# A change to a kernel

A Trainium2 kernel in raw Bass. Each change is traced through the code before it is run; then its result is given, and at the end why.

## The inputs

From the reference program:

~~~python
D_MODEL = 2048
BATCH = 1
SEQ = 1024
DEPTH = 1
CHUNK = 64
N_MEM = 256
EPS = 1e-6
ROPE_THETA = 10000.0
A_HEADS = 16
A_KV_HEADS = 2
A_GROUP = A_HEADS // A_KV_HEADS
A_HEAD_DIM = 64
A_WINDOW = 128
A_WIN_CHUNKS = A_WINDOW // CHUNK
A_WIDTH = A_HEADS * A_HEAD_DIM
B_HEADS = 4
B_NOPE = 128
B_ROPE = 64
B_V = 128
B_Q_RANK = 512
B_KV_RANK = 256
B_WIDTH = B_HEADS * B_V
Q_BLOCK = 128
M_HEADS = 4
M_HEAD_DIM = 128
M_WIDTH = M_HEADS * M_HEAD_DIM
MIX_WIDTH = A_WIDTH + B_WIDTH + M_WIDTH
IN_SPLITS = (A_WIDTH, A_KV_HEADS * A_HEAD_DIM, A_KV_HEADS * A_HEAD_DIM, A_WIDTH,
             B_Q_RANK, B_KV_RANK, B_ROPE, B_WIDTH,
             M_WIDTH, M_WIDTH)
IN_WIDTH = sum(IN_SPLITS)
kernel_name = 'hybrid_swa_mla_memxattn_gated_layer'
_drawn_inputs = setup_inputs
def setup_inputs(seed: int = 0) -> dict:
    key = jax.random.key(seed)
    ks = jax.random.split(key, 24)
    def nrm(k, shape, scale):
        return jax.random.normal(k, shape, dtype=jnp.float32) * scale
    def gain(k, shape):
        return 1.0 + 0.02 * jax.random.normal(k, shape, dtype=jnp.float32)
    x = nrm(ks[0], (BATCH, SEQ, D_MODEL), 1.0)
    mem = nrm(ks[1], (BATCH, N_MEM, D_MODEL), 1.0)
    offset = jax.random.randint(ks[2], (BATCH, 1), 0, 16, dtype=jnp.int32) * CHUNK
    positions = (offset + jnp.arange(SEQ, dtype=jnp.int32)[None, :]).astype(jnp.int32)
    return {
        'x': x,
        'mem': mem,
        'positions': positions,
        'g_in': gain(ks[3], (DEPTH, D_MODEL)),
        'w_in': nrm(ks[4], (DEPTH, D_MODEL, IN_WIDTH), D_MODEL ** -0.5),
        'a_g_q': gain(ks[5], (DEPTH, A_HEAD_DIM)),
        'a_g_k': gain(ks[6], (DEPTH, A_HEAD_DIM)),
        'a_sinks': nrm(ks[7], (DEPTH, A_HEADS), 0.5),
        'b_g_cq': gain(ks[8], (DEPTH, B_Q_RANK)),
        'b_w_q_up': nrm(ks[9], (DEPTH, B_Q_RANK, B_HEADS * (B_NOPE + B_ROPE)), B_Q_RANK ** -0.5),
        'b_g_ckv': gain(ks[10], (DEPTH, B_KV_RANK)),
        'b_w_kv_up': nrm(ks[11], (DEPTH, B_KV_RANK, B_HEADS * (B_NOPE + B_V)), B_KV_RANK ** -0.5),
        'b_g_q_nope': gain(ks[12], (DEPTH, B_NOPE)),
        'b_g_q_rope': gain(ks[13], (DEPTH, B_ROPE)),
        'b_g_k_nope': gain(ks[14], (DEPTH, B_NOPE)),
        'b_g_k_rope': gain(ks[15], (DEPTH, B_ROPE)),
        'm_g_mem': gain(ks[16], (DEPTH, D_MODEL)),
        'm_w_kv': nrm(ks[17], (DEPTH, D_MODEL, 2 * M_WIDTH), D_MODEL ** -0.5),
        'm_g_q': gain(ks[18], (DEPTH, M_HEAD_DIM)),
        'm_g_k': gain(ks[19], (DEPTH, M_HEAD_DIM)),
        'w_o': nrm(ks[20], (DEPTH, MIX_WIDTH, D_MODEL), MIX_WIDTH ** -0.5),
    }
def setup_inputs(seed=0):
    import zlib
    import numpy as np
    out = dict(_drawn_inputs(seed))
    spreads = {}
    factors = {'g_in': 8.0,
     'a_g_q': 8.0,
     'a_g_k': 8.0,
     'a_sinks': 8.0,
     'b_g_cq': 8.0,
     'b_g_ckv': 8.0,
     'b_g_q_nope': 8.0,
     'b_g_q_rope': 8.0,
     'b_g_k_nope': 8.0,
     'b_g_k_rope': 8.0,
     'm_g_mem': 8.0,
     'm_g_q': 8.0,
     'm_g_k': 8.0}
    for name, (base, spread) in spreads.items():
        noise = np.random.default_rng([zlib.crc32(name.encode()), seed]).standard_normal(out[name].shape)
        drawn = base * np.exp(spread * noise) if base else spread * noise
        out[name] = __import__('jax').numpy.asarray(drawn.astype(out[name].dtype))
    for name, factor in factors.items():
        out[name] = (out[name] * factor).astype(out[name].dtype)
    return out
~~~

## The kernel

This version passes the check below. Parts that the changes do not touch are left out, as marked.

~~~python
from contextlib import ExitStack
import concourse.bass as bass
import numpy as np
from concourse import mybir
F32 = mybir.dt.float32
F32R = mybir.dt.float32r
I32 = mybir.dt.int32
ALU = mybir.AluOpType
ACT = mybir.ActivationFunctionType
X = mybir.AxisListType.X
P = 128
D = 2048
SEQ = 1024
KT = D // P
TT = SEQ // P
HALF = 512
NMEM = 256
CHUNK = 64
NCHUNK = SEQ // CHUNK
AH, AKV, AD = 16, 2, 64
AJ = AH // AKV
BH, BN, BR, BV = 4, 128, 64, 128
BQR, BKVR = 512, 256
MH, MD = 4, 128
EPS = 1e-6
# ... lines 26 to 31 left out
ROUND = 1.5 * 2.0 ** 23
_C1 = 6.28125
_C2 = float(np.round((TWO_PI - _C1) * 2.0 ** 20) / 2.0 ** 20)
TWO_PI_PARTS = (_C1, _C2, TWO_PI - _C1 - _C2)
G_KV, G_CQ, G_AQ0, G_AQ1, G_MQ, G_GATE0 = 0, 1, 2, 3, 4, 5
# ... lines 37 to 44 stand in the diff
SPLIT = 2
def wait(e, sem, value):
    if isinstance(value, int) and value <= 0:
        return
    e.wait_ge(sem, value)
class Steps:
    def __init__(self, engine, sem):
        self.engine, self.sem, self.n = engine, sem, 0
    def did(self, ins):
        ins.then_inc(self.sem, 1)
        self.n = self.n + 1
    def settle(self):
        self.engine.wait_ge(self.sem, self.n)
def pipelined(engine, n, body, steps=(), tail=2):
    before = [s.n for s in steps]
    body(0)
    per = [s.n - b for s, b in zip(steps, before)]
    with engine.Fori(1, n - tail) as i:
        for s, b, k in zip(steps, before, per):
            s.n = i * k + b
        body(i)
    for last in range(n - tail, n):
# ... lines 67 to 72 stand in the diff
    with ExitStack() as ctx:
        def sem(name):
            return ctx.enter_context(nc.semaphore(name))
        top = [(nc.sbuf_base + 31) // 32 * 32]
        def region(size):
# ... lines 78 to 81 left out
        def at(name, shape, dt, offset):
            return nc.alloc_sbuf_tensor_at(name, shape, dt, offset=offset)
        R0, R1 = region(KT * SEQ * 4), region(KT * SEQ * 4)
        WRAW = region(RAW * 4096)
        WHI, WLO = region(SPLIT * 4096), region(SPLIT * 4096)
        RS, RT = region(16384), region(16384)
        def small(name, shape, dt=F32):
            size = int(np.prod(shape[1:])) * 4
            return at(name, shape, dt, region((size + 31) // 32 * 32))
# ... lines 91 to 96 left out
                return t
            return place
        h_hi = at("h_hi", [P, KT, SEQ], F32R, R0)
        h_lo = at("h_lo", [P, KT, SEQ], F32R, R1)
        x_raw = at("x_raw", [P, KT, SEQ], F32, R1)
# ... lines 102 to 111 stand in the diff
        kr_t = at("kr_t", [P, TT, 1, 32], F32, R0 + 46080)
        mixed = at("mixed", [P, KT, SEQ], F32, R1)
# ... lines 114 to 119 stand in the diff
        knT = at("knT", [P, BH, SEQ], F32, R0 + 16384)
        vB = at("vB", [P, TT, BH * BV], F32, R0 + 32768)
        qrT = at("qrT", [P, BH // 2, SEQ], F32, R0 + 49152)
        krT = at("krT", [P, 2, SEQ], F32, R0 + 57344)
        ident = small("ident", [P, P])
        cos = small("cos", [P, TT, 32])
        sin = small("sin", [P, TT, 32])
        tab_at = top[0]
# ... lines 128 to 133 left out
        ms_col = small("ms_col", [P, 2])
        cols = small("cols", [P, 2 * KT + 2])
        g_x, g_mem = cols[:, 0:KT], cols[:, KT:2 * KT]
        g_qn, g_kn = cols[:, 2 * KT:2 * KT + 1], cols[:, 2 * KT + 1:2 * KT + 2]
        row_names = (("a_g_q", AD), ("a_g_k", AD), ("b_g_cq", BQR), ("b_g_ckv", BKVR), ("b_g_q_rope", BR),
                     ("b_g_k_rope", BR), ("m_g_q", MD), ("m_g_k", MD), ("invf", 32))
        row_gains = small("row_gains", [P, sum(n for _, n in row_names)])
# ... lines 141 to 146 stand in the diff
        mhalf = small("mhalf", [P, 1])
        kmT = at("kmT", [P, MH, NMEM], F32, rs_row_at)
        vM = at("vM", [P, 2, MH * MD], F32, tab_at)
        ss = small("ss", [P, 64])
        rr = small("rr", [P, 64])
# ... lines 152 to 184 left out
        ps = ctx.enter_context(nc.psum_tensor("ps", [P, 8, HALF], F32))
        def scratch(name, shape):
            return nc.dram_tensor(name, shape, F32, kind="Internal").ap()
# ... lines 188 to 192 left out
        km_s = scratch("km_s", [NMEM, HALF])
        vm_s = scratch("vm_s", [NMEM, HALF])
        row_s = scratch("row_s", [3, SEQ])
        w_loaded = [sem(f"w_loaded{i}") for i in range(RAW)]
        hi_ready, lo_ready, w_used = sem("hi_ready"), sem("lo_ready"), sem("w_used")
        x0_loaded = [sem(f"x0_loaded{i}") for i in range(2)]
        x_loaded = [sem(f"x_loaded{i}") for i in range(KT // 2)]
        h_hi_ready, h_lo_ready = sem("h_hi_ready"), sem("h_lo_ready")
        sq_ready, sq_used, sum_ready = sem("sq_ready"), sem("sq_used"), sem("sum_ready")
        row_stored, col_loaded, col_ready = sem("row_stored"), sem("col_loaded"), sem("col_ready")
        rs_stored, rs_row_loaded = sem("rs_stored"), sem("rs_row_loaded")
        consts_loaded, pool_consts = sem("consts_loaded"), sem("pool_consts")
        angles_ready, trig_ready = sem("angles_ready"), sem("trig_ready")
        acc_done, acc_free, mem_done, mem_free = sem("acc_done"), sem("acc_free"), sem("mem_done"), sem("mem_free")
        t_square, t_ready = sem("t_square"), sem("t_ready")
# ... lines 208 to 216 stand in the diff
        u_loaded = [sem(f"u_loaded{i}") for i in range(2)]
        u_turned, u_chi, u_clo, u_up_q, u_up, u_sq = (
            sem("u_turned"), sem("u_chi"), sem("u_clo"), sem("u_up_q"), sem("u_up"), sem("u_sq"))
        u_q_out, u_kv_out = sem("u_q_out"), sem("u_kv_out")
# ... lines 221 to 231 left out
        A, B, M = Attention("a"), Attention("b"), Attention("m")
# ... lines 233 to 237 left out
        N_CONSTS = 4
        block = ctx.enter_context(nc.Block())
        NTOK = G_MEM0
        POST_MEM = NTOK
        NPOST = NTOK + 2
# ... lines 243 to 249 stand in the diff
            def load_w(n, slot, first=False):
                if not first:
                    sp.wait_ge(hi_ready, n - (RAW - 1))
                    sp.wait_ge(lo_ready, n - (RAW - 1))
                sp.dma_start(w_raw[:, slot, :], io["w"][n]).then_inc(w_loaded[slot], 16)
            def load_x(k2):
                sp.dma_start(x_raw[:, 2 * k2:2 * k2 + 2, :],
                             io["xT"][2 * k2:2 * k2 + 2].rearrange("k p s -> p k s")).then_inc(x_loaded[k2], 16)
            load_w(0, 0, first=True)
            for k in range(2):
                sp.dma_start(x_raw[:, k, :], io["xT"][k]).then_inc(x0_loaded[k], 16)
# ... lines 261 to 266 left out
            with sp.Fori(1, mid // RAW) as i:
                for s in range(RAW):
                    load_w(i * RAW + s, s)
            n = mid
# ... lines 271 to 277 stand in the diff
                sp.dma_start(u_in[:, t % 2, 0:BQR], cq_s[t * P:(t + 1) * P, :]).then_inc(u_loaded[t % 2], 16)
                sp.dma_start(u_in[:, t % 2, BQR:], kv_s[t * P:(t + 1) * P, 256:]).then_inc(u_loaded[t % 2], 16)
            sp.wait_ge(w_used, CH_OUT)
            sp.wait_ge(t_stored, 16 * NPOST)
            sp.dma_start(a_kn[:], kv_s[:, 0:P].rearrange("(t p) n -> p t n", p=P)).then_inc(kn_loaded, 16)
            sp.dma_start(c_km[:], km_s.rearrange("(t p) n -> p t n", p=P)).then_inc(km_loaded, 16)
            aq = aq_s.rearrange("s a n -> s (a n)")
            def load_q(c, par):
                wait(sp, A.turned, c - 1)
                sp.dma_start(a_q[:, par, :], aq[bass.ds(c * CHUNK, CHUNK), :]).then_inc(A.q_loaded[par], 16)
            def load_v(c, par):
                wait(sp, A.pv, c - 1)
                row = max(c - 1, 0) if isinstance(c, int) else c - 1
                sp.dma_start(a_v[:, par, :], kv_s[bass.ds(row * CHUNK, P), P:2 * P]).then_inc(a_v_loaded[par], 16)
# ... lines 292 to 299 left out
            sp.wait_ge(u_done, TT)
            sp.dma_start(vM[:], vm_s.rearrange("(t p) n -> p t n", p=P)).then_inc(vm_loaded, 16)
# ... lines 302 to 325 left out
        def _(pool):
            steps = Steps(pool, pool_sem)
# ... lines 328 to 339 left out
            def rms_col(wave, sums, width, col):
                row = sum_row[:, 0:width]
                steps.did(g.partition_all_reduce(row, sums, P, bass.bass_isa.ReduceOp.add))
                steps.settle()
                pool.dma_start(row_s[wave:wave + 1, 0:width], row[0:1, :]).then_inc(row_stored, 16)
                pool.wait_ge(row_stored, 16 * (wave + 1))
                pool.dma_start(col[:], row_s[wave, 0:width].rearrange("(t p) -> p t", p=P),
                               allow_slow_non_contiguous=True).then_inc(col_loaded, 16)
                pool.wait_ge(col_loaded, 16 * (wave + 1))
                steps.did(g.tensor_scalar(col[:], col[:], 1.0 / D, EPS, ALU.mult, ALU.add))
                steps.settle()
                g.tensor_tensor(col[:], col[:], mhalf[:].to_broadcast([P, width // P]), ALU.pow).then_inc(col_ready, 1)
                pool.wait_ge(col_ready, wave + 1)
            roots = [0]
            def root(width):
                pool.wait_ge(ms_ready, roots[0] + 1)
                g.tensor_tensor(rr[:, 0:width], ss[:, 0:width], mhalf[:].to_broadcast([P, width]),
                                ALU.pow).then_inc(rr_ready, 1)
                roots[0] += 1
            pool.wait_ge(sq_used, KT)
# ... lines 360 to 363 left out
            pool.dma_start(rs_row[:], row_s[2:3, :].to_broadcast([P, SEQ])).then_inc(rs_row_loaded, 16)
            rows = lambda a: a.rearrange("(t p) n -> p t n", p=P)
            for post in range(NTOK):
                if post in ROOTS:
                    root(ROOTS[post])
                if post < G_GATE0:
                    dst = {G_KV: kv_s, G_CQ: cq_s, G_AQ0: aq_s[:, 0, :], G_AQ1: aq_s[:, 1, :],
                           G_MQ: mq_s}[post]
                    dst, src = rows(dst), T[:]
                else:
                    j = 4 * (post - G_GATE0)
# ... lines 375 to 390 stand in the diff
                               ).then_inc(uq_loaded, 16)
            root(8)
            for q in range(2):
                pool.wait_ge(w_used, CH_MEM + CPG + 2 + q)
# ... lines 395 to 401 stand in the diff
            pool.wait_ge(u_up, TT)
            pool.wait_ge(u_done, TT)
            for i in range(NCHUNK // 2):
                wait(pool, A.gates_loaded, 16 * i)
                wait(pool, A.gated, 2 * i - 4)
                tok = slice(i * P, (i + 1) * P)
                pool.dma_start(mixed[:, 0:AJ, tok], gate_s[0:AJ, :, tok].rearrange("j p s -> p j s")
                               ).then_inc(A.gates_loaded, 16)
            for h in range(BH):
                wait(pool, B.gates_loaded, 16 * h)
                pool.wait_ge(A.gated, NCHUNK - 2 * (BH - h))
                pool.dma_start(mixed[:, AJ + h, :], gate_s[AJ + h]).then_inc(B.gates_loaded, 16)
            for i in range(TT // 2):
                wait(pool, M.gates_loaded, 16 * i)
                pool.wait_ge(B.gated, TT * (i + 1) - 1)
                tok = slice(2 * i * P, 2 * (i + 1) * P)
# ... lines 418 to 422 left out
            for og in range(OUT_GROUPS + 2):
                if og >= 2:
                    buf = (S, T)[og % 2]
                    parts = 1 if og - 2 < OUT_GROUPS - 1 else 4
                    for part in range(parts):
                        a, b = TT * part // parts, TT * (part + 1) // parts
                        pool.wait_ge(acc_free, TT * (NTOK + og - 2) + b)
# ... lines 430 to 436 left out
        def gate_sigmoid(act, a, group):
            act.wait_ge(acc_free, TT * (group + 1))
            act.wait_ge(t_stored, 16 * group)
            a.activation(T[:], S[:], ACT.Sigmoid).then_inc(t_square, 1)
        @block.scalar
        def _(act):
            a = nc.scalar
            act.dma_start(cols[:], io["cols"]).then_inc(g_loaded, 16)
            def high(n):
                act.wait_ge(w_loaded[n % RAW], 16 * (n // RAW + 1))
                wait(act, w_used, n - SPLIT + 1)
                a.activation(w_hi[:, n % SPLIT, :], w_raw[:, n % RAW, :], ACT.Copy).then_inc(hi_ready, 1)
# ... lines 449 to 452 left out
            act.wait_ge(g_loaded, 16)
            for c in range(CPG):
                high(c)
                for k in X_TILES[c]:
                    act.wait_ge(x_loaded[k // 2] if k >= 2 else x0_loaded[k], 16)
                    a.activation(h_hi[:, k, :], x_raw[:, k, :], ACT.Copy, scale=g_x[:, k:k + 1]).then_inc(h_hi_ready, 1)
# ... lines 459 to 461 left out
                    a.activation(sq, x_raw[:, k, :], ACT.Square).then_inc(sq_ready, 1)
            def evacuate(group):
                if group == 0:
                    act.wait_ge(col_ready, 1)
                wait(act, t_ready, group)
                for t in range(TT):
                    if t < TT - 1:
                        act.wait_ge(acc_done, (TT - 1) * group + t + 1)
                    else:
                        act.wait_ge(w_used, CPG * (group + 1))
                    a.activation(S[:, t, :], ps[:, t, :], ACT.Copy, scale=rs_col[:, t:t + 1]).then_inc(acc_free, 1)
                if group == 0:
                    act.wait_ge(sq_used, KT)
                else:
# ... lines 476 to 509 stand in the diff
            def up_in(t):
                act.wait_ge(u_turned, t + 1)
                wait(act, u_up, t - 1)
                a.activation(c_hi[:, t % 2].rearrange("p k s -> p (k s)"),
                             ps[:, 0:2, :].rearrange("p a n -> p (a n)")[:, 0:768], ACT.Copy).then_inc(u_chi, 1)
# ... lines 515 to 517 left out
            for m in range(2):
                if m == 0:
                    act.wait_ge(col_ready, 2)
                act.wait_ge(t_ready, NTOK + m)
                for t in range(2):
                    act.wait_ge(mem_done, m + 1) if t == 0 else act.wait_ge(w_used, CH_MEM + CPG * (m + 1))
                    a.activation(S[:, t, :], ps[:, MEM_BANKS[m][t], :], ACT.Copy, scale=ms_col[:, t:t + 1]
# ... lines 525 to 532 stand in the diff
                    act.wait_ge(zeroed, 2)
                    for g in range(2):
                        rows = slice(64 * g, 64 * g + 64)
                        a.activation(krT[rows, g, :], ps[rows, 3:5, :].rearrange("p a n -> p (a n)"), ACT.Copy).then_inc(kr_kept, 1)
                    act.wait_ge(uq_loaded, 32)
                    a.activation(uq_hi[:], uq_raw[:], ACT.Copy).then_inc(up_hi, 1)
                    high(n + 6)
                    act.wait_ge(ukv_loaded, 32)
                    a.activation(ukv_hi[:], ukv_raw[:], ACT.Copy).then_inc(up_hi, 1)
                    high(n + 7)
                    up_in(0)
            def up_out(t):
                if t == 0:
                    act.wait_ge(t_ready, NTOK)
                    act.wait_ge(t_stored, 16 * NTOK)
                act.wait_ge(u_up_q, t + 1)
                wait(act, u_done, t - 1)
# ... lines 550 to 552 left out
                a.activation(u_out[:, t % 2, 768:1280], ps[:, 4, :], ACT.Copy).then_inc(u_kv_out, 1)
                a.activation(vB[:, t, :], ps[:, 5, :], ACT.Copy).then_inc(u_kv_out, 1)
            def up_square(t):
                wait(act, u_kn, t - 1)
                act.wait_ge(u_q_out, t + 1)
                act.wait_ge(u_kv_out, 2 * (t + 1))
                a.activation(u_fin[:, t % 2], u_out[:, t % 2], ACT.Square).then_inc(u_sq, 1)
            def up_keep(t):
# ... lines 561 to 565 left out
                a.activation(qnT[:, :, t * P:(t + 1) * P], ps[:, 6, :].rearrange("p (h s) -> p h s", h=BH), ACT.Copy,
                             scale=g_qn).then_inc(u_qn_kept, 1)
# ... lines 568 to 574 left out
            banks = lambda a, b: ps[:, a:b, :].rearrange("p a n -> p (a n)")
# ... lines 576 to 580 left out
            def exponents(at_, c, par):
                act.wait_ge(at_.max, c + 1)
                wait(act, at_.p_turned, c - 1)
                if at_ is A:
                    a.activation(st[:, par, 4, :], st[:, par, 4, :], ACT.Exp, scale=SCALE_A)
                    for e in range(8):
                        ins = a.activation(a_p[:, par, e, :], ps[:, 2 + 2 * par + e // 4, e % 4 * P:(e % 4 + 1) * P],
                                           ACT.Exp, bias=st[:, par, 1, e:e + 1], scale=SCALE_A,
                                           accum_out=st[:, par, 2, e:e + 1])
# ... lines 590 to 668 left out
        def _(dve):
            v = nc.vector
            steps = Steps(dve, dve_sem)
# ... lines 672 to 674 left out
            def low(n):
                dve.wait_ge(hi_ready, n + 1)
                wait(dve, w_used, n - SPLIT + 1)
                v.tensor_tensor(w_lo[:, n % SPLIT, :], w_raw[:, n % RAW, :], w_hi[:, n % SPLIT, :].bitcast(F32),
                                ALU.subtract).then_inc(lo_ready, 1)
# ... lines 680 to 732 left out
            def mean_squares(pieces):
                for view, a, b, width in pieces:
                    steps.did(v.tensor_reduce(ss[:, a:b], view, X, ALU.add))
                steps.settle()
                for i, (view, a, b, width) in enumerate(pieces):
                    ins = v.tensor_scalar(ss[:, a:b], ss[:, a:b], 1.0 / width, EPS, ALU.mult, ALU.add)
                    if i + 1 < len(pieces):
                        steps.did(ins)
                        steps.settle()
                    else:
                        ins.then_inc(ms_ready, 1)
                roots[0] += 1
# ... lines 745 to 748 left out
            def post(group):
                out = []
                if group == G_KV:
                    out.append(angles)
                    heads = lambda a: a[:, :, 0:128].rearrange("p t (h d) -> p t h d", h=AKV)
# ... lines 754 to 771 left out
                elif group in (G_AQ0, G_AQ1):
                    heads = lambda a: a.rearrange("p t (h d) -> p t h d", h=8)
# ... lines 774 to 793 left out
                elif group in (G_CQ, G_MQ):
                    n, width, gain = (TT, BQR, g_cq) if group == G_CQ else (4 * TT, MD, g_mq)
                    flat = lambda a: a.rearrange("p t (h d) -> p (t h) d", d=width)
                    def squares():
                        dve.wait_ge(t_square, group + 1)
# ... lines 799 to 807 left out
                else:
                    out += [wait_a_chunk, wait_a_chunk, lambda: dve.wait_ge(t_square, group + 1)]
                    def finish():
                        return (v.tensor_tensor(T[:], T[:], S[:], ALU.mult))
                out.append(lambda: (finish().then_inc(t_ready, 1), dve.wait_ge(t_ready, group + 1)))
                return out
            def gate_out(group):
# ... lines 815 to 869 stand in the diff
                                       rr[:, 0:8].unsqueeze(2).to_broadcast([P, TT, BR]), ALU.mult))
                if c in (6, 7):
                    for k in range(3 * c - 18, 3 * c - 15):
                        rotary(kr_b[:], kr_d[:, :, 0:1, :], 1, k, kr_t[:])
# ... lines 874 to 877 left out
            for g in range(2):
                rows = slice(64 - 64 * g, 128 - 64 * g)
                v.memset(krT[rows, g, :], 0.0).then_inc(zeroed, 1)
            def up_in(t):
                dve.wait_ge(u_chi, t + 1)
                v.tensor_tensor(c_lo[:, t % 2].rearrange("p k s -> p (k s)"),
                                ps[:, 0:2, :].rearrange("p a n -> p (a n)")[:, 0:768],
                                c_hi[:, t % 2].rearrange("p k s -> p (k s)").bitcast(F32), ALU.subtract
                                ).then_inc(u_clo, 1)
            low(n + 2)
# ... lines 888 to 898 stand in the diff
            dve.wait_ge(up_hi, 1)
            v.tensor_tensor(uq_lo[:], uq_raw[:], uq_hi[:].bitcast(F32), ALU.subtract).then_inc(up_lo, 1)
            low(n + 7)
            up_in(0)
            dve.wait_ge(up_hi, 2)
            v.tensor_tensor(ukv_lo[:], ukv_raw[:], ukv_hi[:].bitcast(F32), ALU.subtract).then_inc(up_lo, 1)
            dve.wait_ge(mem_free, 4)
            dve.wait_ge(t_stored, 16 * (NTOK + 1))
            v.tensor_copy(T[:, 0:2, :], S[:, 0:2, :]).then_inc(t_ready, 1)
            tables(g_qr)
            def up_squares(t):
                rope, nope = u_fin[:, t % 2, 0:256], u_fin[:, t % 2, 256:1280]
                dve.wait_ge(u_sq, t + 1)
                wait(dve, u_rr, t)
# ... lines 913 to 917 left out
                v.tensor_scalar(ss[:, 8:12], ss[:, 8:12], 1.0 / BR, EPS, ALU.mult, ALU.add).then_inc(u_ms, 1)
# ... lines 919 to 1053 left out
            def add_residual(og):
                buf = (S, T)[og % 2]
                dve.wait_ge(res_loaded[og % 2], 16 * (og // 2 + 1))
                for t in range(TT):
                    if t < TT - 1:
                        dve.wait_ge(acc_done, (TT - 1) * (NTOK + og) + t + 1)
                    else:
                        dve.wait_ge(w_used, CH_OUT + CPG * (og + 1))
                    v.tensor_tensor(buf[:, t, :], ps[:, t, :], buf[:, t, :], ALU.add).then_inc(acc_free, 1)
# ... lines 1063 to 1070 left out
            add_residual(OUT_GROUPS - 1)
        @block.tensor
        def _(pe):
            mm = nc.tensor.matmul
            def three(out, a_hi, a_lo, b_hi, b_lo, start, stop):
# ... lines 1076 to 1082 stand in the diff
                    for kk in range(2):
# ... lines 1084 to 1091 stand in the diff
                                ct, half = b // 2, b % 2
                                col = slice(kk * HALF + ct * P, kk * HALF + (ct + 1) * P)
                                tok = slice(half * HALF, (half + 1) * HALF)
                                ins = three(ps[:, b, :], w_hi[:, slot, col], w_lo[:, slot, col],
                                            h_hi[:, k, tok], h_lo[:, k, tok], k == 0, k == KT - 1)
                            else:
# ... lines 1098 to 1123 stand in the diff
                wait(pe, u_clo, t)
                for k in range(6):
                    ins = turn(ps[:, k // 4, k % 4 * P:(k % 4 + 1) * P], u_in[:, t % 2, k * P:(k + 1) * P], ident[:])
                ins.then_inc(u_turned, 1)
            for m in range(2):
                for c in range(CPG):
                    n = CH_MEM + CPG * m + c
                    pe.wait_ge(lo_ready, n + 1)
                    for kk in range(2):
                        k = 2 * c + kk
                        if m == 0:
# ... lines 1135 to 1142 stand in the diff
                            if k == KT - 1 and t == 0:
                                ins.then_inc(mem_done, 1)
                    ins.then_inc(w_used, 1)
# ... lines 1146 to 1158 stand in the diff
                        ins.then_inc(kr_turned, 1)
            def up(t):
                hi, lo = c_hi[:, t % 2], c_lo[:, t % 2]
                pe.wait_ge(u_clo, t + 1)
                if t == 0:
                    pe.wait_ge(kr_kept, 2)
                    pe.wait_ge(up_lo, 2)
                    pe.wait_ge(mem_free, 4)
                wait(pe, u_q_out, t)
                wait(pe, u_qr_kept, t - 2)
# ... lines 1169 to 1172 left out
                wait(pe, u_kv_out, 2 * t)
# ... lines 1174 to 1178 left out
            def up_back(t):
# ... lines 1180 to 1182 left out
                wait(pe, u_qr_kept, t)
                wait(pe, u_q_out, min(t + 3, TT))
# ... lines 1185 to 1207 left out
            def score(at_, c, par):
                bank = 2 + 2 * par
                if at_ is A:
                    keys = slice(max(c - 1, 0) * CHUNK, max(c - 1, 0) * CHUNK + P)
                    for jp in range(AJ // 2):
                        for g in range(AKV):
                            rows = slice(64 * g, 64 * g + 64)
# ... lines 1215 to 1357 left out
def kernel(x, mem, positions, g_in, w_in, a_g_q, a_g_k, a_sinks, b_g_cq, b_w_q_up, b_g_ckv, b_w_kv_up, b_g_q_nope,
# ... lines 1359 to 1362 left out
    tiles = lambda a: a.reshape(-1, P, a.shape[-1])
    x0, mem0 = f(x)[0], f(mem)[0]
    w = f(w_in)[0]
    cuts = np.cumsum([AH * AD, AKV * AD, AKV * AD, AH * AD, BQR, BKVR, BR, BH * BV, MH * MD, MH * MD])
    aq, ak, av, ag, cq, ckv, kr, bg, mq, mg = np.split(w, cuts[:-1], axis=1)
    paired = lambda a: a.reshape(a.shape[0], AKV, AJ, AD).transpose(0, 2, 1, 3).reshape(a.shape[0], -1)
    wo = f(w_o)[0]
    wo = np.concatenate([paired(wo[:AH * AD].T).T, wo[AH * AD:]], 0)
    def chunks(a):
# ... lines 1372 to 1380 stand in the diff
    assert stream.shape[0] == NCH
    q_up = f(b_w_q_up)[0].reshape(BQR, BH, BN + BR)
    q_up = np.concatenate([q_up[:, :, :BN].reshape(BQR, -1), q_up[:, :, BN:].reshape(BQR, -1)], 1)
# ... lines 1384 to 1390 stand in the diff
        "cols": np.concatenate([f(g_in)[0].reshape(KT, P).T, f(m_g_mem)[0].reshape(KT, P).T, f(b_g_q_nope).T,
                                f(b_g_k_nope).T], 1),
        "rows": np.concatenate([f(a_g_q), f(a_g_k), f(b_g_cq), f(b_g_ckv), f(b_g_q_rope), f(b_g_k_rope), f(m_g_q),
                                f(m_g_k), (10000.0 ** (-np.arange(0, AD, 2, dtype=np.float64) / AD)
# ... lines 1395 to 1397 left out
    sent, io = {}, {}
    for name, a in arrays.items():
        a = np.ascontiguousarray(a)
        sent[f"in_{name}"] = a
        io[name] = nc.dram_tensor(f"in_{name}", a.shape, mybir.dt.from_np(a.dtype), kind="ExternalInput").ap()
    io["y"] = nc.dram_tensor("out_y", (SEQ, D), F32, kind="ExternalOutput").ap()
# ... lines 1404 to 1406 left out
~~~

## The check

Each version is built for the chip and then run in the instruction-level simulator with its race detector on. The run must end, and the outputs must be finite and agree with the reference within bounds. A version can fail by a data race, a semaphore race, a deadlock, NaN or inf, wrong values, a read of memory that it has not written, or a refusal by the build. The simulator fills memory that was never written with NaN and refuses most reads of bytes that still belong to an earlier tile.

## Change 1, to the kernel above

~~~diff
--- before.py
+++ after.py
@@ -37,8 +37,9 @@
 NGATE = 4
 G_MEM0 = G_GATE0 + NGATE
 CPG = KT // 2
-CH_KR = G_MEM0 * CPG
-CH_MEM = CH_KR + 1
+G_LAST = G_MEM0 - 1
+CH_KR = G_LAST * CPG
+CH_MEM = G_MEM0 * CPG + 1
 CH_OUT = CH_MEM + 2 * CPG
 NCH = CH_OUT + (D // HALF) * CPG
 RAW = 3
@@ -67,6 +68,8 @@
         for s, b, k in zip(steps, before, per):
             s.n = b + last * k
         body(last)
+def first(group):
+    return CPG * group + (1 if group == G_LAST else 0)
 def below(c, n):
     return c < n if isinstance(c, int) else True
 def layer(nc, io):
@@ -102,10 +105,9 @@
         m_hi = at("m_hi", [P, KT, NMEM], F32R, R0)
         m_lo = at("m_lo", [P, KT, NMEM], F32R, R1)
         mem_raw = at("mem_raw", [P, KT, NMEM], F32, R1)
-        m_sq = at("m_sq", [P, KT, NMEM], F32, R0 + 16384)
-        m_sums = at("m_sums", [P, NMEM], F32, R1 + 20480)
-        m_parts = at("m_parts", [P, 4, NMEM], F32, R1 + 16384)
-        kr_a = at("kr_a", [BR, SEQ], F32, R0 + 33792)
+        m_nat = at("m_nat", [P, 2, D], F32, R0 + 16384)
+        mk_sq = at("mk_sq", [P, 2, HALF], F32, R0 + 16384)
+        mk_out = at("mk_out", [P, 2, HALF], F32, R0 + 20480)
         kr_b = at("kr_b", [P, TT, 1, BR], F32, R0 + 37888)
         kr_c = at("kr_c", [P, TT, BR], F32, R0 + 39936)
         kr_d = at("kr_d", [P, TT, 2, BR], F32, R0 + 41984)
@@ -114,6 +116,7 @@
         w_raw = at("w_raw", [P, RAW, 1024], F32, WRAW)
         w_hi = at("w_hi", [P, SPLIT, 1024], F32R, WHI)
         w_lo = at("w_lo", [P, SPLIT, 1024], F32R, WLO)
+        w_parts = at("w_parts", [P, 2, SPLIT, 1024], F32R, WHI)
         S = at("S", [P, 8, HALF], F32, RS)
         T = at("T", [P, 8, HALF], F32, RT)
         qnT = at("qnT", [P, BH, SEQ], F32, R0)
@@ -141,6 +144,8 @@
         ends = np.cumsum([n for _, n in row_names])
         g_aq, g_ak, g_cq, g_ckv, g_qr, g_kr, g_mq, g_mk, invf = (
             row_gains[:, int(e) - n:int(e)] for e, (_, n) in zip(ends, row_names))
+        kr_a = at("kr_a", [P, SEQ], F32, tab_at)
+        stack = small("stack", [P, BR])
         sinks = small("sinks", [P, AJ])
         posi = small("posi", [P, TT], I32)
         pos = small("pos", [P, TT])
@@ -208,9 +213,9 @@
         t_stored, ms_ready, rr_ready = sem("t_stored"), sem("ms_ready"), sem("rr_ready")
         dve_sem, pool_sem = sem("dve_steps"), sem("pool_steps")
         mem_loaded = [sem(f"mem_loaded{i}") for i in range(4)]
-        m_hi_ready, m_lo_ready, m_squared = sem("m_hi_ready"), sem("m_lo_ready"), sem("m_squared")
-        g_loaded = sem("g_loaded")
-        h_quarter_used = sem("h_quarter_used")
+        m_hi_ready, m_lo_ready, m_summed = sem("m_hi_ready"), sem("m_lo_ready"), sem("m_summed")
+        mem_nat_loaded, gate_part = sem("mem_nat_loaded"), sem("gate_part")
+        g_loaded, stacked = sem("g_loaded"), sem("stacked")
         kr_raw, kr_back, kr_nat, kr_sq, kr_norm, kr_turned, kr_kept = (
             sem("kr_raw"), sem("kr_back"), sem("kr_nat"), sem("kr_sq"), sem("kr_norm"), sem("kr_turned"), sem("kr_kept"))
         uq_loaded, ukv_loaded, up_hi, up_lo = sem("uq_loaded"), sem("ukv_loaded"), sem("up_hi"), sem("up_lo")
@@ -243,7 +248,8 @@
         ROOTS = {G_KV: 24, G_CQ: 8, G_AQ0: 64, G_AQ1: 64, G_MQ: 32}
         OUT_GROUPS = D // HALF
         X_TILES = ((0, 1), (2, 3), (4, 5, 6), (7, 8, 9), (10, 11, 12), (13, 14, 15), (), ())
-        MEM_BANKS = ((5, 6), (7, 2))
+        MEM_BANKS = ((3, 4), (5, 6))
+        LAST_BANKS = (2, 3, 4, 5, 6, 7, 0, 1)
         BSTEPS = [(h, t) for h in range(BH) for t in range(TT)]
         @block.sync
         def _(sp):
@@ -271,7 +277,7 @@
             while n < CH_OUT:
                 load_w(n, n % RAW)
                 n += 1
-            sp.wait_ge(w_used, CH_KR + 1)
+            sp.wait_ge(w_used, CH_MEM)
             for t in range(TT):
                 if t >= 2:
                     sp.wait_ge(u_turned, t - 1)
@@ -375,16 +381,20 @@
                     dst = gate_s[j:j + 4].rearrange("c p s -> p c s")
                     src = T[:].rearrange("p (c h) n -> p c (h n)", h=2)
                 if post == NTOK - 1:
-                    pool.wait_ge(h_quarter_used, 1)
+                    pool.wait_ge(w_used, first(G_LAST) + 2)
                     for q in range(4):
                         pool.dma_start(mem_raw[:, 4 * q:4 * q + 4, :], io["memT"][4 * q:4 * q + 4].rearrange("k p s -> p k s")
                                        ).then_inc(mem_loaded[q], 16)
+                    pool.wait_ge(w_used, first(G_LAST) + 4)
+                    pool.dma_start(m_nat[:], io["mem"].rearrange("t p n -> p t n")).then_inc(mem_nat_loaded, 16)
+                    pool.wait_ge(m_summed, 2)
+                    steps.did(g.tensor_scalar(ms_col[:], ms_col[:], 1.0 / D, EPS, ALU.mult, ALU.add))
+                    steps.settle()
+                    g.tensor_tensor(ms_col[:], ms_col[:], mhalf[:].to_broadcast([P, 2]), ALU.pow).then_inc(col_ready, 1)
+                    root(8)
                 pool.wait_ge(t_ready, post + 1)
                 pool.dma_start(dst, src).then_inc(t_stored, 16)
-            root(8)
-            pool.wait_ge(sum_ready, 1)
-            rms_col(1, m_sums[:], NMEM, ms_col)
-            pool.wait_ge(w_used, CH_KR + 1)
+            pool.wait_ge(w_used, CH_MEM)
             for q in range(2):
                 pool.wait_ge(w_used, CH_MEM + CPG - 1 + q)
                 pool.dma_start(uq_raw[:, 2 * q:2 * q + 2, :], io["w_q_up"][2 * q:2 * q + 2].rearrange("k p n -> p k n")
@@ -395,7 +405,7 @@
                 pool.dma_start(ukv_raw[:, q, :], io["w_kv_up"][q]).then_inc(ukv_loaded, 16)
             for m in range(2):
                 pool.wait_ge(t_ready, POST_MEM + m + 1)
-                pool.dma_start(rows(km_s if m == 0 else vm_s), T[:, 0:2, :]).then_inc(t_stored, 16)
+                pool.dma_start(rows(km_s if m == 0 else vm_s), mk_out[:] if m == 0 else T[:, 0:2, :]).then_inc(t_stored, 16)
             for t in range(TT):
                 pool.wait_ge(u_ms, t + 1)
                 g.tensor_tensor(rr[:, 0:12], ss[:, 0:12], mhalf[:].to_broadcast([P, 12]), ALU.pow).then_inc(u_rr, 1)
@@ -476,34 +486,44 @@
                     act.wait_ge(t_stored, 16 * group)
                 act.wait_ge(acc_free, TT * (group + 1))
                 a.activation(T[:], S[:], ACT.Square).then_inc(t_square, 1)
-            for group in range(1, NTOK + 1):
-                for c in range(CPG if group < NTOK else 1):
-                    high(CPG * group + c)
+            def memory_high(q):
+                act.wait_ge(mem_loaded[q], 16)
+                for k in range(4 * q, 4 * q + 4):
+                    a.activation(m_hi[:, k, :], mem_raw[:, k, :], ACT.Copy, scale=g_mem[:, k:k + 1]
+                                 ).then_inc(m_hi_ready, 1)
+            def memory_square(t):
+                act.wait_ge(mem_nat_loaded, 16)
+                a.activation(m_nat[:, t, :], m_nat[:, t, :], ACT.Square, accum_out=ms_col[:, t:t + 1]).then_inc(m_summed, 1)
+            for group in range(1, NTOK):
+                if group == G_LAST:
+                    high(CH_KR)
+                for c in range(CPG):
+                    high(first(group) + c)
                     if c == 0 and group - 1 < G_GATE0:
                         evacuate(group - 1)
+                    if c == 0 and group == G_LAST:
+                        act.wait_ge(w_used, CH_KR + 1)
+                        a.activation(kr_a[:], ps[:, 0:2, :].rearrange("p a n -> p (a n)"), ACT.Copy).then_inc(kr_raw, 1)
                     if c == 1 and group == 1:
                         act.wait_ge(angles_ready, 1)
                         for tile in (sin, cos):
                             a.activation(tile[:], tile[:], ACT.Sin).then_inc(trig_ready, 1)
                     if c == 1 and group - 1 >= G_GATE0:
                         gate_sigmoid(act, a, group - 1)
+                    if c >= 4 and group == G_LAST:
+                        memory_high(c - 4)
+                    if c >= 6 and group == G_LAST:
+                        memory_square(c - 6)
+            def gate_sigmoid_part(q):
+                if q == 0:
+                    act.wait_ge(acc_free, TT * NTOK)
+                    act.wait_ge(t_stored, 16 * G_LAST)
+                a.activation(T[:, 2 * q:2 * q + 2, :], S[:, 2 * q:2 * q + 2, :], ACT.Sigmoid).then_inc(gate_part, 1)
             high(CH_MEM)
-            gate_sigmoid(act, a, NTOK - 1)
-            act.wait_ge(consts_loaded, 16 * N_CONSTS)
-            act.wait_ge(h_quarter_used, 2)
-            def memory_parts(q):
-                act.wait_ge(mem_loaded[q], 16)
-                part = slice(4 * q, 4 * q + 4)
-                a.activation(m_sq[:, part, :], mem_raw[:, part, :], ACT.Square).then_inc(m_squared, 1)
-                for k in range(4 * q, 4 * q + 4):
-                    a.activation(m_hi[:, k, :], mem_raw[:, k, :], ACT.Copy, scale=g_mem[:, k:k + 1]
-                                 ).then_inc(m_hi_ready, 1)
-            for q in range(4):
-                memory_parts(q)
-            act.wait_ge(w_used, CH_KR + 1)
-            a.activation(kr_a[:], ps[0:BR, 0:2, :].rearrange("p a n -> p (a n)"), ACT.Copy).then_inc(kr_raw, 1)
             for c in range(1, CPG):
                 high(CH_MEM + c)
+                if c <= 4:
+                    gate_sigmoid_part(c - 1)
                 if c == 3:
                     act.wait_ge(kr_nat, 1)
                     a.activation(kr_c[:], kr_b[:, :, 0, :], ACT.Square).then_inc(kr_sq, 1)
@@ -525,8 +545,7 @@
                                  ).then_inc(mem_free, 1)
                 if m == 0:
                     act.wait_ge(mem_free, 2)
-                    act.wait_ge(t_stored, 16 * NTOK)
-                    a.activation(T[:, 0:2, :], S[:, 0:2, :], ACT.Square).then_inc(t_square, 1)
+                    a.activation(mk_sq[:], S[:, 0:2, :], ACT.Square).then_inc(t_square, 1)
                     for k in range(n + 3, n + 6):
                         high(k)
                     act.wait_ge(kr_turned, 1)
@@ -815,55 +834,59 @@
                 if group == G_GATE0:
                     dve.wait_ge(rs_row_loaded, 16)
                 dve.wait_ge(t_ready, group)
-                for b in range(8):
-                    if b < 7:
-                        dve.wait_ge(acc_done, 7 * group + b + 1)
+                for i, b in enumerate(range(8) if group < G_LAST else LAST_BANKS):
+                    if i < 7:
+                        dve.wait_ge(acc_done, 7 * group + i + 1)
                     else:
-                        dve.wait_ge(w_used, CPG * (group + 1))
+                        dve.wait_ge(w_used, first(group) + CPG)
                     half = b % 2
                     v.tensor_tensor(S[:, b, :], ps[:, b, :], rs_row[:, half * HALF:(half + 1) * HALF], ALU.mult
                                     ).then_inc(acc_free, 1)
                 dve.wait_ge(acc_free, 8 * (group + 1))
-            for group in range(1, NTOK + 1):
-                todo = post(group - 1)
-                if group == NTOK:
-                    low(CPG * group)
-                    gate_out(group - 1)
-                    break
-                for c in range(CPG):
-                    low(CPG * group + c)
-                    if c == 0 and group - 1 >= G_GATE0:
-                        gate_out(group - 1)
-                    if c >= 1:
-                        for step in todo[2 * c - 2:2 * c]:
-                            step()
-                assert len(todo) <= 2 * (CPG - 1)
-            def memory_parts(q):
+            def memory_low(q):
                 for k in range(4 * q, 4 * q + 4):
                     dve.wait_ge(m_hi_ready, k + 1)
                     v.scalar_tensor_tensor(out=m_lo[:, k, :], in0=mem_raw[:, k, :], scalar=g_mem[:, k:k + 1],
                                            in1=m_hi[:, k, :].bitcast(F32), op0=ALU.mult, op1=ALU.subtract
                                            ).then_inc(m_lo_ready, 1)
-                dve.wait_ge(m_squared, q + 1)
-                steps.did(v.tensor_reduce(m_parts[:, q, :], m_sq[:, 4 * q:4 * q + 4, :].rearrange("p k s -> p s k"), X,
-                                          ALU.add))
+            for group in range(1, NTOK):
+                todo = post(group - 1)
+                if group == G_LAST:
+                    low(CH_KR)
+                    gate_out(group - 1)
+                for c in range(CPG):
+                    low(first(group) + c)
+                    if c == 0 and G_GATE0 <= group - 1 < G_LAST - 1:
+                        gate_out(group - 1)
+                    if c >= 1:
+                        for step in todo[2 * c - 2:2 * c]:
+                            step()
+                    if group == G_LAST and c == 3:
+                        v.tensor_tensor(stack[:], ident[:, 0:BR], ident[:, BR:2 * BR], ALU.add).then_inc(stacked, 1)
+                    if group == G_LAST and c >= 4:
+                        memory_low(c - 4)
+                assert len(todo) <= 2 * (CPG - 1)
+            def gate_part_out(q):
+                dve.wait_ge(gate_part, q + 1)
+                part = slice(2 * q, 2 * q + 2)
+                return v.tensor_tensor(T[:, part, :], T[:, part, :], S[:, part, :], ALU.mult)
             low(CH_MEM)
-            for step in todo:
-                step()
-            for q in range(4):
-                memory_parts(q)
-            steps.settle()
-            v.tensor_reduce(m_sums[:], m_parts[:].rearrange("p q s -> p s q"), X, ALU.add).then_inc(sum_ready, 1)
+            gate_out(G_LAST)
             for c in range(1, CPG):
                 low(CH_MEM + c)
                 if c == 2:
                     dve.wait_ge(kr_back, 1)
                     v.tensor_tensor(kr_b[:, :, 0, :], ps[:, 2, :].rearrange("p (t d) -> p t d", t=TT),
                                     rs_col[:].unsqueeze(2).to_broadcast([P, TT, BR]), ALU.mult).then_inc(kr_nat, 1)
+                if c == 4:
                     tables(g_kr)
                 if c == 3:
                     dve.wait_ge(kr_sq, 1)
                     mean_squares([(kr_c[:], 0, 8, BR)])
+                if c in (2, 3, 5, 6):
+                    ins = gate_part_out((2, 3, 5, 6).index(c))
+                    if c == 6:
+                        ins.then_inc(t_ready, 1)
                 if c == 5:
                     rooted()
                     do(v.tensor_tensor(kr_b[:, :, 0, :], kr_b[:, :, 0, :],
@@ -888,11 +911,11 @@
             low(n + 3)
             heads = lambda a: a[:, 0:2, :].rearrange("p t (h d) -> p (t h) d", d=MD)
             dve.wait_ge(t_square, NTOK + 1)
-            mean_squares([(heads(T), 0, 8, MD)])
+            mean_squares([(mk_sq[:].rearrange("p t (h d) -> p (t h) d", d=MD), 0, 8, MD)])
             low(n + 4)
             rooted()
             do(v.tensor_tensor(heads(S), heads(S), rr[:, 0:8].unsqueeze(2).to_broadcast([P, 8, MD]), ALU.mult))
-            v.tensor_tensor(heads(T), heads(S), g_mk.unsqueeze(1).to_broadcast([P, 8, MD]), ALU.mult
+            v.tensor_tensor(mk_out[:].rearrange("p t (h d) -> p (t h) d", d=MD), heads(S), g_mk.unsqueeze(1).to_broadcast([P, 8, MD]), ALU.mult
                             ).then_inc(t_ready, 1)
             low(n + 5)
             low(n + 6)
@@ -1076,7 +1099,7 @@
                 mm(out, a_hi, b_hi, start=start, stop=False)
                 mm(out, a_hi, b_lo, start=False, stop=False)
                 return mm(out, a_lo, b_hi, start=False, stop=stop)
-            def token_group(g, n0, tok_parts=None, gates=False, slot0=0):
+            def token_group(g, n0, tok_parts=None, gates=False, slot0=0, banks=tuple(range(8))):
                 for c in range(CPG):
                     slot, n = (slot0 + c) % SPLIT, n0 + c
                     pe.wait_ge(lo_ready, n + 1)
@@ -1084,8 +1107,10 @@
                         k = 2 * c + kk
                         if tok_parts is not None:
                             pe.wait_ge(h_lo_ready, tok_parts + k + 1)
-                        for b in range(8):
-                            if k == 0:
+                        for i, b in enumerate(banks):
+                            if k == 0 and b < banks[0]:
+                                pe.wait_ge(kr_raw, 1)
+                            elif k == 0:
                                 wait(pe, acc_free, g * 8 + (b - 7))
                             w = slice(kk * HALF, (kk + 1) * HALF)
                             if gates:
@@ -1098,26 +1123,26 @@
                                 tok = slice(b * P, (b + 1) * P)
                                 ins = three(ps[:, b, :], h_hi[:, k, tok], h_lo[:, k, tok],
                                             w_hi[:, slot, w], w_lo[:, slot, w], k == 0, k == KT - 1)
-                            if k == KT - 1 and b < 7:
+                            if k == KT - 1 and i < 7:
                                 ins.then_inc(acc_done, 1)
                     ins.then_inc(w_used, 1)
             token_group(0, 0, tok_parts=0)
             with pe.Fori(1, G_GATE0) as g:
                 token_group(g, g * CPG)
-            with pe.Fori(G_GATE0, NTOK) as g:
+            with pe.Fori(G_GATE0, G_LAST) as g:
                 token_group(g, g * CPG, gates=True)
             pe.wait_ge(lo_ready, CH_KR + 1)
             slot = CH_KR % SPLIT
-            pe.wait_ge(acc_free, 8 * (NTOK - 1) + 2)
+            pe.wait_ge(acc_free, 8 * (G_LAST - 1) + 2)
             for k in range(KT):
                 w = slice(k * BR, (k + 1) * BR)
                 for half in range(2):
                     tok = slice(half * HALF, (half + 1) * HALF)
-                    ins = three(ps[0:BR, half, :], w_hi[:, slot, w], w_lo[:, slot, w], h_hi[:, k, tok], h_lo[:, k, tok],
-                                k == 0, k == KT - 1)
-                if k in (KT // 4 - 1, KT // 2 - 1):
-                    ins.then_inc(h_quarter_used, 1)
+                    mm(ps[:, half, :], w_parts[:, :, slot, w], h_hi[:, k, tok], start=(k == 0), stop=(k == KT - 1))
+                    ins = mm(ps[0:BR, half, :], w_hi[:, slot, w], h_lo[:, k, tok], start=False, stop=(k == KT - 1),
+                             skip_group_check=True)
             ins.then_inc(w_used, 1)
+            token_group(G_LAST, first(G_LAST), gates=True, slot0=first(G_LAST) % SPLIT, banks=LAST_BANKS)
             turn = nc.tensor.transpose
             def up_in(t):
                 pe.wait_ge(u_loaded[t % 2], 32 * (t // 2 + 1))
@@ -1135,8 +1160,7 @@
                             pe.wait_ge(m_lo_ready, k + 1)
                         for t in range(2):
                             if k == 0:
-                                pe.wait_ge(acc_free, 8 * NTOK)
-                                wait(pe, kr_nat, m)
+                                pe.wait_ge(acc_free, 8 * G_LAST + 3 if m == 0 else 8 * NTOK)
                             tok, w = slice(t * P, (t + 1) * P), slice(kk * HALF, (kk + 1) * HALF)
                             ins = three(ps[:, MEM_BANKS[m][t], :], m_hi[:, k, tok], m_lo[:, k, tok], w_hi[:, n % SPLIT, w],
                                         w_lo[:, n % SPLIT, w], k == 0, k == KT - 1)
@@ -1146,13 +1170,16 @@
                     if (m, c) == (0, 1):
                         pe.wait_ge(pool_consts, 1)
                         pe.wait_ge(kr_raw, 1)
+                        pe.wait_ge(stacked, 1)
                         for t in range(TT):
-                            ins = turn(ps[:, 2, t * BR:(t + 1) * BR], kr_a[:, t * P:(t + 1) * P], ident[0:BR, 0:BR])
+                            ins = mm(ps[:, 2, t * BR:(t + 1) * BR], kr_a[:, t * P:(t + 1) * P], stack[:], start=True,
+                                     stop=True)
                         ins.then_inc(kr_back, 1)
                     if (m, c) == (1, 6):
                         up_in(0)
                     if (m, c) == (1, 3):
                         pe.wait_ge(kr_norm, 1)
+                        pe.wait_ge(mem_free, 2)
                         for t in range(TT):
                             ins = turn(ps[:, 3 + t // 4, t % 4 * P:(t % 4 + 1) * P],
                                        kr_d[:, t].rearrange("p a d -> p (a d)"), ident[:])
@@ -1372,9 +1399,11 @@
         a = a.reshape(CPG, 2, P, -1, HALF)
         return a.transpose(3, 0, 2, 1, 4).reshape(-1, P, 2 * HALF)
     front = np.concatenate([ak, av, ckv, cq, paired(aq), mq, paired(ag), bg, mg], 1)
+    front = chunks(front)
     stream = np.concatenate([
-        chunks(front),
+        front[:CH_KR],
         kr.reshape(KT, P, BR).transpose(1, 0, 2).reshape(1, P, KT * BR),
+        front[CH_KR:],
         chunks(f(m_w_kv)[0]),
         chunks(wo),
     ], 0)
@@ -1384,7 +1413,7 @@
     kv_up = f(b_w_kv_up)[0].reshape(BKVR, BH, BN + BV)
     kv_up = np.concatenate([kv_up[:, :, :BN].reshape(BKVR, -1), kv_up[:, :, BN:].reshape(BKVR, -1)], 1)
     arrays = {
-        "w": stream, "xT": tiles(x0.T), "memT": tiles(mem0.T), "x": x0,
+        "w": stream, "xT": tiles(x0.T), "memT": tiles(mem0.T), "mem": tiles(mem0), "x": x0,
         "w_q_up": tiles(q_up), "w_kv_up": tiles(kv_up),
         "positions": f(positions)[0].reshape(TT, P).T.astype(np.int32),
         "sinks": f(a_sinks)[0].reshape(AKV, AJ // 2, 2).transpose(2, 0, 1).reshape(2, AJ),
~~~

### Trace

1. Hunks, in order.
 - Constants: G_LAST = 8, CH_KR = 64 (was 72), CH_MEM = 9·8+1 = 73 (same number), CH_OUT = 89; `first(g)` = 8g, plus 1 for g = 8, so first(8) = 65.
 - Buffers: m_sq, m_sums, m_parts go; m_nat (R0+16384, 16 KiB), mk_sq (R0+16384) and mk_out (R0+20480) come; w_parts covers WHI and WLO; kr_a moves to tab_at with 128 partitions; `stack` is new.
 - Semaphores: m_squared and h_quarter_used go; m_summed, mem_nat_loaded, gate_part, stacked come.
 - MEM_BANKS becomes (3,4),(5,6); LAST_BANKS = 2..7,0,1.
 - Sync: wait CH_MEM instead of CH_KR+1 (both 73).
 - Pool: the memory loads in post 8 wait for `w_used` instead of `h_quarter_used`, m_nat is loaded and ms_col is computed there, root(8) moves, mk_out is stored for m = 0.
 - ACT: kr_a, memory_high, memory_square inside group 8; gate 8 becomes four parts on gate_part; the memory square writes mk_sq.
 - DVE: gate_out order, memory_low, stack, gate parts, mk_sq and mk_out.
 - PE: kr group before gate group 8, banks order, waits, kr transpose by `stack`.
 - Host: the kr chunk moves to index 64; `mem` is a new input.

2. Stream order. `front[:CH_KR]` gives chunks 0..63, kr is 64, `front[64:]` is 65..72, memory starts at 73. Front has 9 groups × 8 = 72 chunks, so the indices agree with CH_KR, first(8) and CH_MEM. Closed by the slices at `CH_KR`; `assert stream.shape[0] == NCH` checks only the total.

3. kr matmul. `w_parts[:, :, slot, w]` is [P, 2, 64]: w_hi and w_lo columns, 128 stationary columns, since WHI and WLO are allocated consecutively at 8192 bytes each. Rows 0..63 hold hi·hi plus hi·lo, rows 64..127 hold lo·hi. `stack` = ident[:, 0:64] + ident[:, 64:128] adds the two halves in the transposing matmul. The second matmul has start=False after the first has set the quadrants' bits, so it accumulates. `stop` on the first at k = 15 has no hardware effect: the Trainium skill (PSUM) states that last_mm behaves as 0x0. The group check is switched off by `skip_group_check=True` on the second. No fault shown.

4. Banks. kr uses banks 0, 1 after acc_free ≥ 58, the first two reads of gate_out(7). Group 8 starts at bank 2: acc_free ≥ 64+(2-7) = 59, the third read; bank 7 asks 64. Banks 0, 1 wait for kr_raw, ACT's copy out. gate_out(8) walks LAST_BANKS with acc_done 56+i+1, the last with w_used 73, matching seven increments per group. Memory m = 0 uses banks 3, 4 after acc_free ≥ 67, when banks 2, 3, 4 were read; kr_back into bank 2 follows on PE. m = 1 uses 5, 6 after 72. The second transpose into 3, 4 gets `pe.wait_ge(mem_free, 2)`. Closed.

5. Does anything overwrite h too early? mem_raw/m_lo occupy R1 bytes 0..16383, which are h_lo tiles 0..3, loaded after w_used ≥ 67 (group 8 chunks 0 and 1, k = 0..3). m_hi covers h_hi tiles 0..3 and follows that load. m_nat covers h_hi tiles 4..7, loaded after w_used ≥ 69 (k = 0..7). kr itself finished at w_used 65. mk_sq and mk_out lie inside m_nat: ACT's squares of m_nat precede, and m_summed ≥ 2 leads to col_ready, long before. Closed by the w_used thresholds.

6. Does group 8 lock up? Pool enters post 8 after storing post 7, needing t_ready 8. DVE gives that in group 8 from todo, before `memory_low(0)` at c = 4, if its list is the printed few entries. ACT's `memory_high(0)` at c = 4 waits mem_loaded, which needs w_used 67; PE gets chunks 65 and 66 from c = 0, 1. mem_nat needs 69, PE chunk 68, given at c = 3. `memory_square` waits at c = 6. All reach their values.

7. Memory phase. ACT runs gate_sigmoid_part(0..3) at c = 1..4; DVE multiplies at c = 2, 3, 5, 6 and raises t_ready to 9 at c = 6. kr: kr_nat at DVE c = 2, kr_sq at ACT c = 3, the mean at DVE c = 3, pool `root(8)` in post 8 before its t_ready 9 wait, `rooted()` at c = 5. m_summed ≥ 2 before the root is met in group 8. No cycle there.

8. What counted on the old gate_sigmoid(8)? `gate_sigmoid` ends with `.then_inc(t_square, 1)`. The removed line is `gate_sigmoid(act, a, NTOK - 1)`; its replacement raises only `gate_part`. t_square is now raised as follows: evacuate(0..4) at groups 1..5 gives 5; gate_sigmoid runs when `c == 1 and group - 1 >= G_GATE0`, at groups 6, 7, 8 for gates 5, 6, 7, giving 8. Then the m = 0 memory square, `a.activation(mk_sq[:], S[:, 0:2, :], ACT.Square).then_inc(t_square, 1)`, gives 9.

9. Who waits? `post(group)` waits group+1, at most 8 for group 7: met. After the memory keys DVE still runs `dve.wait_ge(t_square, NTOK + 1)`, an unchanged line, with NTOK = 9: value 10. Before the change there were nine increments from groups 0..8 plus one, exactly 10. Now the count stops at 9.

10. Could a later increment rescue it? After that wait DVE would write mk_out and raise t_ready to 10. ACT, after its m = 0 part, enters m = 1 and waits `act.wait_ge(t_ready, NTOK + m)` = 10, so ACT runs no later code. Even sooner, ACT's `high` calls fill both w_hi slots and stall: low(n+4) stands behind DVE's blocked wait, so PE stops using chunks. Pool waits at its next `root(8)`, ahead of the km_s store, for the `ms_ready` that DVE's mean on `mk_sq` would raise. An unseen earlier t_square increment is excluded by the per-group waits of group+1, which a surplus would have let through early in the passing version. Nothing can raise the semaphore.

11. Remaining places. `mean_squares` on mk_sq and the store of mk_out are never reached. The kr_a bytes at tab_at are read by PE before `tables(g_kr)`, which was moved to c = 4, behind DVE's wait on kr_back at c = 2. `stack` is written at group 8, c = 3, and PE waits `stacked`.

12. Weighing: buffers and banks close by their thresholds; the t_square count is certain on every schedule, at 9 against a wait for 10. The forecast is a hang: DVE at the memory-key mean, with ACT, PE, pool and sync stuck behind it.

Verdict before the run: it deadlocks (chance of passing: 4 in 100).

### Result

The version was refused by the build.

~~~text
AssertionError: matmul: the stationary operand (lhsT) lowers to [[4096, 128], [2048, 2], [1, 64]], which must be a [K, M] pattern with exactly one free dimension (got 3 dims including the partition dim); slice or rearrange lhsT so its free dims merge (the compiler back end: "RHS AP can only have one free dimension")
  line 1433, in kernel: layer(nc, io)
  line 1095, in layer: @block.tensor
  line 1141, in _: mm(ps[:, half, :], w_parts[:, :, slot, w], h_hi[:, k, tok], start=(k == 0), stop=(k == KT - 1))
~~~

## Trying a fix

The builder rejects `w_parts[:, :, slot, w]` as a stationary operand. Its pattern has partition step 4096, then two free dims: `[2048, 2]` steps from `w_hi` to `w_lo`, and `[1, 64]` walks `BR` columns. 2048 is not 64, so they cannot merge, while one free dim is allowed. The new first `mm` in the kr group set it off. A repair can put each tile's 64 high and 64 low columns side by side. Slot 0 of WHI and WLO together holds 2 x 1024 elements, exactly 16 tiles of 128, so kr's split can be written there in that order. This keeps the stacked product and its two matmuls. Separately, steps 8 to 10 of the trace hold: `t_square` ends at 9 while DVE waits `NTOK + 1`, 10, so that wait has to become `NTOK`.

~~~diff
--- before.py
+++ after.py
@@ -118,4 +118,6 @@
         w_lo = at("w_lo", [P, SPLIT, 1024], F32R, WLO)
         w_parts = at("w_parts", [P, 2, SPLIT, 1024], F32R, WHI)
+        kr_parts = w_parts[:, :, CH_KR % SPLIT, :].rearrange("p a (k n) -> p a k n", n=P)
+        kr_chunk = w_raw[:, CH_KR % RAW, :].rearrange("p (a k n) -> p a k n", a=2, n=BR)
         S = at("S", [P, 8, HALF], F32, RS)
         T = at("T", [P, 8, HALF], F32, RT)
@@ -497,5 +499,7 @@
             for group in range(1, NTOK):
                 if group == G_LAST:
-                    high(CH_KR)
+                    act.wait_ge(w_loaded[CH_KR % RAW], 16 * (CH_KR // RAW + 1))
+                    act.wait_ge(w_used, CH_KR - SPLIT + 1)
+                    a.activation(kr_parts[:, :, :, 0:BR], kr_chunk, ACT.Copy).then_inc(hi_ready, 1)
                 for c in range(CPG):
                     high(first(group) + c)
@@ -853,5 +857,8 @@
                 todo = post(group - 1)
                 if group == G_LAST:
-                    low(CH_KR)
+                    dve.wait_ge(hi_ready, CH_KR + 1)
+                    dve.wait_ge(w_used, CH_KR - SPLIT + 1)
+                    v.tensor_tensor(kr_parts[:, :, :, BR:2 * BR], kr_chunk, kr_parts[:, :, :, 0:BR].bitcast(F32),
+                                    ALU.subtract).then_inc(lo_ready, 1)
                     gate_out(group - 1)
                 for c in range(CPG):
@@ -911,5 +918,5 @@
             low(n + 3)
             heads = lambda a: a[:, 0:2, :].rearrange("p t (h d) -> p (t h) d", d=MD)
-            dve.wait_ge(t_square, NTOK + 1)
+            dve.wait_ge(t_square, NTOK)
             mean_squares([(mk_sq[:].rearrange("p t (h d) -> p (t h) d", d=MD), 0, 8, MD)])
             low(n + 4)
@@ -1133,12 +1140,12 @@
                 token_group(g, g * CPG, gates=True)
             pe.wait_ge(lo_ready, CH_KR + 1)
-            slot = CH_KR % SPLIT
             pe.wait_ge(acc_free, 8 * (G_LAST - 1) + 2)
             for k in range(KT):
-                w = slice(k * BR, (k + 1) * BR)
                 for half in range(2):
                     tok = slice(half * HALF, (half + 1) * HALF)
-                    mm(ps[:, half, :], w_parts[:, :, slot, w], h_hi[:, k, tok], start=(k == 0), stop=(k == KT - 1))
-                    ins = mm(ps[0:BR, half, :], w_hi[:, slot, w], h_lo[:, k, tok], start=False, stop=(k == KT - 1),
+                    mm(ps[:, half, :], kr_parts[:, k // CPG, k % CPG, :], h_hi[:, k, tok], start=(k == 0),
+                       stop=(k == KT - 1))
+                    ins = mm(ps[0:BR, half, :], kr_parts[:, k // CPG, k % CPG, 0:BR], h_lo[:, k, tok], start=False,
+                             stop=(k == KT - 1),
                              skip_group_check=True)
             ins.then_inc(w_used, 1)
~~~

Each stationary slice is now one run of 128 or 64 elements. Both writers wait for `w_used` 63, when chunk 62 has released slot 0 of both halves, and chunk 66 rewrites it only after 65. `hi_ready` and `lo_ready` still rise once per chunk. The ninth `t_square` increment is the memory square that DVE needs. Risks are three free dims on ACT and DVE, the group flags around `skip_group_check`, and left-out lines that overlap `kr_a` or `mk_out`. A pass is more likely than not. Chance of passing: 66 in 100.

The patched version passed the check.

The run confirms the two mends together: the build accepts the operand, the run ends and the values agree; neither was run alone, and the patched version was not run on a chip. The patch cures the fault. It keeps the stacked product and its two matmuls per tile and half, and adds no wait beyond those that `high` and `low` made. For chunk 64, slot 0 of `w_hi` and of `w_lo` each holds high and low columns mixed.

## Why change 1 failed

The deciding rule comes from the message: the stationary operand of a matmul without a DoubleRow `perf_mode`, as here, must be a [K, M] pattern with exactly one free dimension. Two regions that follow each other in memory do not meet it when the operand takes the same run of several columns from each and that run is shorter than the step between them. Before the change the kr group passed slices of `w_hi` and `w_lo` separately, each a single run of columns.

The second rule is a count: a wait for at least a value needs increments on its semaphore that add up to it, here one at a time. Before the change `gate_sigmoid(act, a, NTOK - 1)` supplied one of the ten; its replacement raises `gate_part` instead.

On a chip. The build refuses this version, so no program exists and nothing reaches a chip.

The trace in hindsight. Step 3 went wrong. It read `w_parts[:, :, slot, w]` as "128 stationary columns", checked that WHI and WLO are adjacent, and closed with "No fault shown", without writing the operand as steps and counts. The shape `[P, 2, SPLIT, 1024]` and the index `slot` show the gap, and other printed matmuls slice a single run such as `w_hi[:, slot, col]`.

Steps 8 to 10 found a second fault. Their recount of `t_square` holds, and the patched version waits `dve.wait_ge(t_square, NTOK)`. The hang itself was not run, because the build stopped first. The verdict was right that the version fails, but named a deadlock where the build refused it.

To carry over. When a change passes a new view as lhsT, such as one over two weight buffers, write out its steps and counts: without a DoubleRow `perf_mode`, the free dimensions must merge into one, or the build refuses the matmul.
